# A change to a kernel

A Trainium2 kernel in Tile. Each change is traced through the code before it is run; then its result is given, and at the end why.

## The inputs

From the reference program:

~~~python
D_MODEL = 2048
BATCH = 1
SEQ = 256
DEPTH = 1
RET_HEADS = 4
RET_HEAD_DIM = 256
RET_WIDTH = RET_HEADS * RET_HEAD_DIM
RET_CHUNK = 128
RET_ROPE_THETA = 10000.0
MOBA_HEADS = 8
MOBA_HEAD_DIM = 128
MOBA_WIDTH = MOBA_HEADS * MOBA_HEAD_DIM
MOBA_BLOCK = 256
MOBA_TOPK = 3
MOBA_Q_CHUNK = 64
ROPE_THETA = 500000.0
ROT_DIM = MOBA_HEAD_DIM // 4
D_FF = 5632
CONV_WIDTH = 3
EPS = 1e-6
IN_SIZES = (RET_WIDTH, RET_WIDTH, RET_WIDTH, RET_WIDTH,
            MOBA_WIDTH, MOBA_WIDTH, MOBA_WIDTH,
            D_MODEL, D_MODEL)
IN_TOTAL = sum(IN_SIZES)
kernel_name = "hybrid_retention_moba_convffn"
_drawn_inputs = setup_inputs
def setup_inputs(seed: int = 0) -> dict:
    key = jax.random.key(seed)
    ks = jax.random.split(key, 14)
    f32 = jnp.float32
    def normal(k, shape, scale):
        return jax.random.normal(k, shape, f32) * scale
    def gain(k, shape):
        return 1.0 + 0.05 * jax.random.normal(k, shape, f32)
    return {
        "x": jax.random.normal(ks[0], (BATCH, SEQ, D_MODEL), f32),
        "attn_norm_w": gain(ks[1], (DEPTH, D_MODEL)),
        "w_in": normal(ks[2], (DEPTH, D_MODEL, IN_TOTAL), D_MODEL ** -0.5),
        "ret_norm_w": gain(ks[3], (DEPTH, RET_WIDTH)),
        "w_ret_up": normal(ks[4], (DEPTH, RET_WIDTH, D_MODEL), RET_WIDTH ** -0.5),
        "w_moba_up": normal(ks[5], (DEPTH, MOBA_WIDTH, D_MODEL), MOBA_WIDTH ** -0.5),
        "w_out": normal(ks[6], (DEPTH, D_MODEL, D_MODEL), D_MODEL ** -0.5),
        "ffn_norm_w": gain(ks[7], (DEPTH, D_MODEL)),
        "w_ffn_up": normal(ks[8], (DEPTH, D_MODEL, 2 * D_FF), D_MODEL ** -0.5),
        "conv_w": normal(ks[9], (DEPTH, CONV_WIDTH, 2 * D_FF), CONV_WIDTH ** -0.5),
        "conv_b": normal(ks[10], (DEPTH, 2 * D_FF), 0.01),
        "w_ffn_down": normal(ks[11], (DEPTH, D_FF, D_MODEL), D_FF ** -0.5),
        "final_norm_w": gain(ks[12], (D_MODEL,)),
    }
def setup_inputs(seed=0):
    import zlib
    import numpy as np
    out = dict(_drawn_inputs(seed))
    spreads = {}
    factors = {'ret_norm_w': 3.491, 'conv_b': 8.0}
    for name, (base, spread) in spreads.items():
        noise = np.random.default_rng([zlib.crc32(name.encode()), seed]).standard_normal(out[name].shape)
        drawn = base * np.exp(spread * noise) if base else spread * noise
        out[name] = __import__('jax').numpy.asarray(drawn.astype(out[name].dtype))
    for name, factor in factors.items():
        out[name] = (out[name] * factor).astype(out[name].dtype)
    return out
~~~

## The kernel

This version passes the check below. Parts that the changes do not touch are left out, as marked.

~~~python
import functools
from contextlib import ExitStack
import numpy as np
import concourse.bass as bass
import concourse.tile as tile
from concourse import mybir
from concourse._compat import with_exitstack
F32 = mybir.dt.float32
F32R = mybir.dt.float32r
AF = mybir.ActivationFunctionType
OP = mybir.AluOpType
AX = mybir.AxisListType
PSUM = bass.MemoryType.PSUM
P = 128
S = 256
NT = S // P
D = 2048
KD = D // P
RH, RD = 4, 256
MH, MD = 8, 128
DFF = 5632
NFB = DFF // P
CW = 512
# ... lines 24 to 26 left out
NVEC = V_CONV + 4 * 2 * NFB
RAW_BUFS, PART_BUFS = 4, 4
def pieces_in():
    rw, mw = RH * RD, MH * MD
    rq, rk, rv, rg = 0, rw, 2 * rw, 3 * rw
    mq = 4 * rw
    mk, mv = mq + mw, mq + 2 * mw
    gr = mq + 3 * mw
    gm = gr + D
    out = []
    for hg in range(2):
        for hp in range(2):
            h = 4 * hg + 2 * hp
            out.append(("mqk", h, [(b + MD * x, MD) for x in (h, h + 1) for b in (mk, mq)]))
            if hp == 0:
                out.append(("mv", hg, [(mv + CW * hg, CW)]))
    for hg in range(2):
        vg = [("rv", hg, [(rv + CW * hg, CW)]), ("rg", hg, [(rg + CW * hg, CW)])]
        qk = [("rqk", h, [(rk + RD * h, RD), (rq + RD * h, RD)]) for h in (2 * hg, 2 * hg + 1)]
        out += qk + vg if hg else vg + qk
    gates = [(("gr", c, [(gr + CW * c, CW)]), ("gm", c, [(gm + CW * c, CW)])) for c in range(D // CW)]
    return out, gates
def plan():
    first, gates = pieces_in()
    groups = [(k, n, "w_in", cols, D) for k, n, cols in first]
    for c in range(D // CW):
        for k, n, cols in gates[c]:
            groups.append((k, n, "w_in", cols, D))
        groups.append(("um", c, "w_moba_up", [(CW * c, CW)], MH * MD))
        groups.append(("ur", c, "w_ret_up", [(CW * c, CW)], RH * RD))
    for c in range(D // CW):
        groups.append(("wo", c, "w_out", [(CW * c, CW)], D))
    for f in range(0, NFB, 2):
        cols = [(b + P * x, P) for x in (f, f + 1) for b in (0, DFF)]
        groups.append(("up", f, "w_ffn_up", cols, D))
    for c in range(D // CW):
        groups.append(("dn", c, "w_ffn_down", [(CW * c, CW)], DFF))
    return groups
SEVEN = ((4, 5, 7, 8, 10, 11, 13, 14, 16, 17), (2, 3, 5, 6, 8, 9, 11, 12, 14, 15))
SEVEN_K = ((0, 1, 2, 3, 4, 5, 6, 7, 8, 9), (4, 5, 6, 7, 2, 3, 8, 9, 0, 1))
IN_PLACE = (4, 7, 10, 13, 16)
SUMS_IN_UP = (6, 10, 12, 16, 20, 24, 28, 32, 36, 38)
SUMS_FROM = {1: (2, "xb2"), 4: (4, "xb1"), 5: (3, "ua"), 6: (5, "xb1"), 7: (6, "q1"), 8: (7, "q1"), 10: (8, "wb"),
# ... lines 70 to 76 stand in the diff
    for i in range(n):
        k = where.index(i) if i in where else rest.pop(0)
        out.append((i in where, [(g, k) for g in first]))
    return out
def middle():
    out = []
    for c in range(D // CW):
        out += paired([("gr", c), ("gm", c)], SEVEN_GATES[c], KD // 2)
        for g in (("um", c), ("ur", c)):
            out += [(False, [(g, k), (g, k + 1)]) for k in (0, 2)]
    for p in range(2):
        out += paired([("wo", 2 * p), ("wo", 2 * p + 1)], SEVEN_OUT[p], KD // 2)
    return out
def down():
    out = []
    for p, where in enumerate(SEVEN):
        c = 2 * p
        rest = list(range(len(where), NFB // 4 * 2))
        for i in range(NFB // 2):
            if p == 1 and i == NFB // 2 - 4:
                for d in (c, c + 1):
                    out += [(False, [(rest[j], d), (rest[j + 1], d)]) for j in (0, 2)]
                break
            k = SEVEN_K[p][where.index(i)] if i in where else rest.pop(0)
            out.append((i in where, [(k, c), (k, c + 1)]))
    return out
@with_exitstack
def block(ctx: ExitStack, tc: tile.TileContext, a):
# ... lines 105 to 107 left out
    rp = ctx.enter_context(tc.tile_pool(name="rp", bufs=1, side="right"))
    wp = ctx.enter_context(tc.tile_pool(name="wp", bufs=1))
    wq = ctx.enter_context(tc.tile_pool(name="wq", bufs=1))
    ps = ctx.enter_context(tc.tile_pool(name="ps", bufs=1, space=PSUM))
    banks = ExitStack()
    spare = {"att": banks.enter_context(tc.tile_pool(name="psa", bufs=1, space=PSUM))}
# ... lines 114 to 122 stand in the diff
    wts = a["wts"]
    n_halves = wts.shape[0]
    at_half, order = {}, []
    for kind, n, _, _, rows in groups:
        at_half[kind, n] = sum(r for *_, r in groups[:len(at_half)]) // 256
    for kind, n, _, _, rows in groups:
        if kind == "gr" and n == 0:
            order += [at_half[g] + k for _, two in middle() for g, k in two]
        if kind == "up" or len(order) < at_half["gr", 0]:
# ... lines 132 to 158 stand in the diff
    def load(n, *some):
        if n < n_halves:
            if n not in raws:
                raws[n] = rp.tile([P, 2 * CW], F32, name="raw", bufs=RAW_BUFS)
            if n - 1 in ready:
                nc.sync.dma_start(raws[n][:, :CW], wts[order[n], :, :CW])
                nc.sync.dma_start(raws[n][:, CW:], differences[ready[n - 1], :, 3 * CW:])
# ... lines 166 to 171 stand in the diff
                parts[n] = [wp.tile([P, 2 * CW], F32R, name=x, bufs=PART_BUFS) for x in ("whi", "wlo")]
            for w in some or spans(n):
                split2(parts[n][0][:, w], parts[n][1][:, w], raws[n][:, w])
            if not some or some[0] == spans(n)[-1]:
                raws.pop(n)
                load(n + RAW_BUFS)
    def split2(hi, lo, full, scale=None):
        if scale is None:
            nc.scalar.activation(hi, full, AF.Copy)
            nc.vector.tensor_sub(lo, full, f32(hi))
        else:
            nc.scalar.activation(hi, full, AF.Copy, scale=scale)
            nc.vector.scalar_tensor_tensor(lo, full, scale, f32(hi), op0=OP.mult, op1=OP.subtract)
    stream, between = [], []
    def mm(out, a, b, to=between, **kw):
        to.append(lambda: nc.tensor.matmul(out, a, b, **kw))
# ... lines 188 to 199 left out
    def flip(out, full):
        between.append(lambda: nc.tensor.transpose(out, full, ident))
    def issue():
        middle = len(stream) // 2
        for one_mm in stream[:middle] + between + stream[middle:]:
# ... lines 205 to 211 left out
    def second_pair():
        if "up" not in spare:
            banks.close()
            spare.pop("att")
            spare["up"] = banks.enter_context(tc.tile_pool(name="psu", bufs=1, space=PSUM))
        return spare["up"].tile([P, 2, 512], F32, name="acc2", bufs=2)
    def pair(ap):
        return ap.rearrange("p (a t) -> p a t", a=2)
    def twice(ap):
        return ap[:, None, :].to_broadcast([ap.shape[0], 2, ap.shape[1]])
# ... lines 222 to 228 left out
    def across(r):
        t = att("across")
        for j in range(NT):
# ... lines 232 to 234 left out
    def spawn(task, *args, after=0):
        def stages():
            for _ in range(after):
                yield
            rest = task(*args)
            if rest is not None:
                yield from rest
        tasks.append(stages())
    def run_tasks():
        for g in list(tasks):
            try:
                next(g)
            except StopIteration:
                tasks.remove(g)
# ... lines 249 to 253 left out
    mhalf = sb.tile([P, NT], F32, name="mhalf")
    nc.gpsimd.memset(mhalf, -0.5)
    xtiles = []
    for i, n in enumerate((4, 4, 2, 6)):
        x = px.tile([P, n, 2, S], F32R, name=f"xb{i}", bufs=1)
        xtiles += [x[:, j:j + 2] for j in range(0, n, 2)]
    xb = [xtiles[k // 2][:, k % 2] for k in range(KD)]
    xh, xl = [[x[:, i, :] for x in xb] for i in range(2)]
    ot = {k: px.tile([P, 8, S], F32R, name="ot" + k) for k in ("rh", "rl", "mh", "ml")}
    orows = a["out"].rearrange("(t p) d -> p t d", p=P)
    xrows = a["x"].rearrange("(t p) d -> p t d", p=P)
    p0 = pool(right, "p0", "right")
    p1 = pool(left, "p1")
    k1 = {}
    big = {}
    xts, big["xt"] = {}, {}
    def load_x(k, n=4):
        if k % 8 == 0:
            x = big["xt"][k // 8] = wq.tile([P, 2, D // 2], F32, name="xt", tag=f"q{k // 8}", bufs=1)
# ... lines 273 to 275 left out
    def part_x(k):
        for j in range(k, min(k + 2, KD)):
            split2(xh[j], xl[j], xts[j // 4][:, j % 4, :], vec[:, V_ATTN + j:V_ATTN + j + 1])
            if k == 0:
                part(0, spans(0)[j])
    def setup():
        cst = {}
        def fetch(*names):
            for name in names:
                p = a[name].shape[0]
                cst[name] = p0.tile([p, a[name].shape[1]], F32, name=name)
                nc.sync.dma_start(cst[name], a[name])
        for _ in range(3):
            yield
        sums = p0.tile([P, NT, 2], F32, name="sums")
# ... lines 291 to 315 left out
        nc.vector.reduce_sum(ss, sums, axis=AX.X)
# ... lines 317 to 330 left out
    def keep_v(fulls, vh, vl):
        for t, full in enumerate(fulls):
            split2(vh[:, t], vl[:, t], full.rearrange("p (h d) -> p h d", h=vh.shape[2]), k1["r1"][:, t:t + 1])
    swap16 = [(i + 16) % 32 for i in range(32)]
    def summed(acc, name):
        full = p1.tile([P, 2, S], F32, name=name, tag="full", bufs=2)
# ... lines 337 to 339 left out
    def moba(full, h):
        sw = p1.tile([32, 2, S], F32, name="sw", tag="tmp", bufs=2)
        nc.vector.stream_shuffle(sw, full[:32], swap16)
        nc.vector.tensor_mul(full, full, twice(k1["mcos"]))
        nc.vector.tensor_mul(sw, sw, twice(k1["msin"]))
        nc.vector.tensor_add(full[:32], full[:32], sw)
        yield
        both = p1.tile([P, 2, 2, S], F32R, name="mkq", tag="kq", bufs=4)
        kh, kl = both[:, 0], both[:, 1]
        split2(kh, kl, full)
        yield
# ... lines 351 to 353 left out
        yield
        st = p1.tile([P, 3, 2], F32, name="st", bufs=2)
        pe = p1.tile([P, 384], F32, name="pe", bufs=2)
        rows = (slice(0, P), slice(P, 384))
        own = s[:, :512].rearrange("p (t k) -> p t k", k=S)[:, :, :P]
        nc.vector.tensor_add(own, own, twice(k1["mask"]))
        for t, w in enumerate(rows):
            nc.vector.tensor_reduce(st[:, 0, t:t + 1], s[:, w], axis=AX.X, op=OP.max, negate=True)
        nc.vector.tensor_scalar_mul(st[:, 1, :], st[:, 0, :], MD ** -0.5)
        yield
        for t, w in enumerate(rows):
            nc.scalar.activation(pe[:, w], s[:, w], AF.Exp, scale=MD ** -0.5, bias=st[:, 1, t:t + 1],
                                 accum_out=st[:, 2, t:t + 1])
        ri = p1.tile([P, 2], F32, name="ri", bufs=2)
        nc.vector.reciprocal(ri, st[:, 2, :])
        for t, w in enumerate(rows):
            nc.vector.tensor_scalar_mul(pe[:, w], pe[:, w], ri[:, t:t + 1])
        yield
# ... lines 372 to 375 left out
        yield
        th = p1.tile([P, 384], F32R, name="th", bufs=2)
        tl = p1.tile([P, 384], F32R, name="tl", bufs=2)
        split2(th, tl, pt[:, :384])
        yield
        o = att("o")
        vh, vl = now["mv", h // 4]
        v = [[x[:, t, h % 4, :] for x in (vh, vl)] for t in range(NT)]
        mm3(o[:, :S], *v[0], th[:, :S], tl[:, :S], True, False)
        mm3(o[:, P:S], *v[1], th[:, S:], tl[:, S:], False, True)
        yield
        split2(ot["mh"][:, h, :], ot["ml"][:, h, :], o[:, :S])
    def retention(fulls, h):
        hv = slice((h % 2) * RD, (h % 2 + 1) * RD)
        hs, ls = [], []
        for full in fulls:
            b = p1.tile([P, 2, S], F32, name="rb", tag="tmp", bufs=2)
            for i in range(2):
                nc.vector.tensor_mul(b[:, i, :], full[:, 1 - i, :], k1["rsin"][:, i, :])
            nc.vector.tensor_mul(full, full, twice(k1["rcos"]))
            nc.vector.tensor_add(full, full, b)
        yield
        for full in fulls:
            both = p1.tile([P, 2, 2, S], F32R, name="rkq", tag="kq", bufs=4)
            hs.append(both[:, 0])
            ls.append(both[:, 1])
            split2(hs[-1], ls[-1], full)
        yield
# ... lines 404 to 409 left out
        yield
        full = p1.tile([P, 384], F32, name="sd", tag="pe", bufs=2)
        nc.vector.tensor_mul(full[:, :S], s[:, :S], k1["decay"][:, h, :])
        rest = p1.tile([P, 2, P], F32, name="rest", bufs=1)
        nc.vector.tensor_mul(rest, pair(s[:, S:]), twice(k1["decay"][:, h, :P]))
        nc.vector.tensor_add(full[:, S:], rest[:, 0, :], rest[:, 1, :])
        yield
        th = p1.tile([P, 384], F32R, name="rth", tag="th", bufs=2)
        tl = p1.tile([P, 384], F32R, name="rtl", tag="tl", bufs=2)
        split2(th, tl, full)
        for _ in range(5 if h == 2 else 1):
            yield
        vh, vl = now["rv", h // 2]
        o = att("ro")
        v = [[x[:, t, h % 2, :] for x in (vh, vl)] for t in range(NT)]
        mm3(o[:, :RD], th[:, :P], tl[:, :P], *v[0], True, True)
        mm3(o[:, RD:], th[:, P:S], tl[:, P:S], *v[0], True, False)
        mm3(o[:, RD:], th[:, S:], tl[:, S:], *v[1], False, True)
        yield
        ss = p1.tile([P, NT], F32, name="rss", bufs=2)
        on = p1.tile([P, NT, RD], F32, name="on", **({"tag": "full", "bufs": 2} if h == 3 else {"bufs": 1}))
        for t in range(NT):
            nc.scalar.activation(on[:, t, :], o[:, t * RD:(t + 1) * RD], AF.Square, accum_out=ss[:, t:t + 1])
        r = rsqrt("rr", ss, RD)
        for _ in range(1 + h // 2):
            yield
        gate = now["rg", h // 2]
        for t in range(NT):
            nc.vector.scalar_tensor_tensor(on[:, t, :], o[:, t * RD:(t + 1) * RD], r[:, t:t + 1], gate[:, t, hv],
                                           op0=OP.mult, op1=OP.mult)
        yield
        tr = att("tr")
        for i in range(2):
            for t in range(NT):
                w = slice(i * P, (i + 1) * P)
                flip(tr[:, i * S + t * P:i * S + (t + 1) * P], on[:, t, w])
        yield
        ks = [(2 * h + i, tr[:, i * S:(i + 1) * S], vec[:, V_RET + 2 * h + i:V_RET + 2 * h + i + 1]) for i in range(2)]
        for k, full, w in ks:
            nc.scalar.activation(ot["rh"][:, k, :], full, AF.Copy, scale=w)
# ... lines 450 to 455 stand in the diff
                w = slice((2 * b + i) * P, (2 * b + i + 1) * P)
                for t in range(NT):
                    flip(two[b][:, i * S + t * P:i * S + (t + 1) * P], full[:, t, w])
        yield
        for b in range(2):
            k = 4 * c + 2 * b
# ... lines 462 to 467 stand in the diff
                    split2(xh[k + i], xl[k + i], two[b][:, i * S:(i + 1) * S],
                           vec[:, V_FFN + k + i:V_FFN + k + i + 1])
    def x2_half(pool_x, tag):
        return pool_x.tile([P, NT, 2 * CW], F32, name="x2", tag=tag, bufs=1)
    def x2_of(c, n=1):
        return big["x2"][c // 2][:, :, c % 2 * CW:(c % 2 + n) * CW]
    def squares(c):
        x2 = x2_of(c)
        for t in range(NT):
            nc.scalar.activation(big["junk"], x2[:, t, :], AF.Square, accum_out=big["ss2"][:, t, c:c + 1])
    def second_norm():
        ss = sb.tile([P, NT], F32, name="ss2t")
        nc.vector.reduce_sum(ss, big["ss2"], axis=AX.X)
        r = rsqrt("r2", ss, D)
        yield
        b = across(r)
        yield
        big["r2b"] = sb.tile([P, S], F32, name="r2b")
        nc.vector.tensor_copy(big["r2b"], b)
    def ffn_slot(f):
        if f < 8:
            return ot["rh"][:, f, :], ot["rl"][:, f, :]
        if f < 16:
            return ot["mh"][:, f - 8, :], ot["ml"][:, f - 8, :]
        return big["gh"][:, f - 16, :], big["gl"][:, f - 16, :]
    def ffn(acc, f):
# ... lines 494 to 497 left out
        nc.vector.tensor_mul(u[:, :, 2:], y, twice(big["r2b"]))
        yield
        cv = [vec[:, V_CONV + 4 * (f + j * NFB):V_CONV + 4 * (f + j * NFB) + 4] for j in range(2)]
# ... lines 501 to 506 left out
        yield
# ... lines 508 to 510 left out
        yield
        split2(*ffn_slot(f), g)
    def finish(acc, t, more):
# ... lines 514 to 520 left out
        if more is None:
# ... lines 522 to 524 left out
        for i, v in enumerate(pieces):
            nc.vector.tensor_add(v, more[i], v)
            sq = flat(big["got"][1])[:, (2 * t + i) * half:(2 * t + i + 1) * half]
# ... lines 528 to 547 left out
    def opened(kind, n):
        if kind in ("mv", "rv"):
            if kind == "mv":
                now[kind, n] = [ot["m" + x][:, 4 * n:4 * n + 4, :].rearrange("p h (t d) -> p t h d", t=NT) for x in "hl"]
            else:
                now[kind, n] = [ot["r" + x][:, 4 * n:4 * n + 4, :].rearrange("p (h t) d -> p t h d", t=NT) for x in "hl"]
        elif kind == "rg":
            now[kind, n] = p1.tile([P, NT, CW], F32, name="gate", bufs=1)
        if kind == "rv" and n == 1:
# ... lines 557 to 573 stand in the diff
            if kind == "mv":
                both = p1.tile([P, NT, CW], F32, name="vfull", tag="gate", bufs=1)
                fulls = [both[:, t, :] for t in range(NT)]
            else:
                fulls = [p1.tile([P, CW], F32, name="vfull", tag="full", bufs=2) for _ in range(NT)]
            for t, full in enumerate(fulls):
                nc.scalar.activation(full, acc[:, t, :], AF.Copy)
            spawn(keep_v, fulls, *now[kind, n], after=0 if kind == "rv" else 1 if n else 3)
        elif kind == "rg":
            for t in range(NT):
                nc.scalar.activation(now[kind, n][:, t, :], acc[:, t, :], AF.Silu, scale=k1["r1"][:, t:t + 1])
        elif kind == "mqk":
            for x, t in enumerate((acc, more)):
                spawn(moba, summed(t, "mfull"), n + x, after=5 + x if n == 0 else 2 * x)
        elif kind == "rqk":
            spawn(retention, [summed(t, "rfull") for t in (acc, more)], n)
        elif kind == "up":
# ... lines 591 to 596 stand in the diff
                big["wb"] = pf.tile([P, 2, CW], F32, name="room", tag="wb", bufs=1)
                ua, ub = (pf.tile([P, n * S + 4], F32, name=x, bufs=1) for x, n in (("ua", 4), ("ub", 6)))
                y1, u1 = ua[:, :2 * S], ua[:, 2 * S:]
                u0, y0 = ub[:, :2 * S + 4], ub[:, 2 * S + 4:4 * S + 4]
# ... lines 601 to 607 left out
    idle = p1.tile([P, 2, S], F32, name="idle", tag="tmp", bufs=2)
    nc.vector.memset(idle[:, 0, :], 0.0)
    t = att("idle")
    for _ in range(5):
# ... lines 612 to 627 left out
    def wide_products(accs, k0, halves, nk, blocks):
        tiles = [(k0 + 2 * h + j, hl, b, slice(j * CW + b * P, j * CW + (b + 1) * P))
                 for h, hl in enumerate(halves) for j in range(2) for b in blocks]
        for kt, (hi, _), b, w in tiles:
            mm(accs[b], hi[:, w], xb[kt], start=kt == 0, stop=False, to=stream)
        for kt, (_, lo), b, w in tiles:
            mm(accs[b][:, :S], lo[:, w], xh[kt], start=False, stop=kt == nk - 1, to=stream)
    def seven_parts(n, tt, th, tl):
        r, q = raws.pop(n), raws.pop(n + 1)
        b11, b21, b12, b22 = r[:, :CW], r[:, CW:], q[:, :CW], q[:, CW:]
        for i in range(2):
            parts[n + i] = [wp.tile([P, 2 * CW], F32R, name=x, bufs=PART_BUFS) for x in ("whi", "wlo")]
        nc.vector.tensor_sub(tt[0], b22, b21)
        nc.vector.tensor_sub(b22, b22, b12)
        nc.vector.tensor_sub(tt[1], b12, tt[0])
# ... lines 643 to 655 stand in the diff
        f = 2 * k
        if kind in ("gr", "gm"):
            return [xtiles[k][:, :, x, :] for x in range(2)]
        if kind in ("um", "ur", "wo"):
            tiles = [big["m" + x][f // 4] if kind == "wo" else ot[kind[1] + x] for x in "hl"]
            if kind == "wo":
                f %= 4
            return [x[:, f:f + 2, :] for x in tiles]
        if f < 16:
            x = "rm"[f // 8]
            return ot[x + "h"][:, f % 8:f % 8 + 2, :], ot[x + "l"][:, f % 8:f % 8 + 2, :]
        return big["gh"][:, f - 16:f - 14, :], big["gl"][:, f - 16:f - 14, :]
    def sums_tile(pool_k, tag):
        return pool_k.tile([P, 2, 4, P], F32R, name="s", tag=tag, bufs=1)
    def gate_sums(k):
        if k % 2 == 0:
            big.setdefault("sums", []).append(wq.tile([P, 2, 2, 4, P], F32R, name="s", tag=f"q{k // 2}", bufs=1))
        return big["sums"][k // 2][:, k % 2]
    def seven_sums(k, out, kind="dn"):
        ah, al = two_blocks(k, kind)
        room = big["room"]
        x, sums = room[0].rearrange("p (k t) -> p k t", k=2), room[1].rearrange("p (i t) -> p i t", i=4)
        nc.vector.tensor_add(x, f32(ah), f32(al))
        nc.vector.tensor_add(sums[:, 0, :], x[:, 0, P:], x[:, 1, P:])
        nc.vector.tensor_sub(sums[:, 2, :], x[:, 1, P:], x[:, 1, :P])
        nc.vector.tensor_sub(sums[:, 1, :], sums[:, 0, :], x[:, 1, :P])
        nc.vector.tensor_sub(sums[:, 3, :], x[:, 0, :P], sums[:, 1, :])
        big["s", kind, k] = out
        hi, lo = out[:, 0], out[:, 1]
        nc.scalar.activation(hi, sums, AF.Copy)
        nc.vector.tensor_sub(lo, sums, f32(hi))
    def get_sums(k, tag):
        if tag in ("xb1", "q1"):
            if k % 2 == 0:
                big[tag] = (px if tag == "xb1" else wq).tile([P, 2, 2, 4, P], F32R, name="s", tag=tag, bufs=1)
            s = big[tag][:, k % 2]
        else:
            s = sums_tile(px if tag == "xb2" else big["pf"], tag)
        big["s", "dn", k] = s
        nc.sync.dma_start(f32(s).rearrange("p a i t -> p (a i t)"), sums_kept[k])
    def get_differences(j):
        n = sevens[j] if j < len(sevens) else None
        if n in ready:
            nc.sync.dma_start(flat(big["got"][j % 2]), differences[ready[n], :, :3 * CW])
    def split_differences(j, th, tl):
        split2(th, tl, big["got"][j % 2])
        get_differences(j + 2)
    def seven_products(xs, sums, t124, accs, halves):
# ... lines 704 to 707 left out
        ss = [[sums[:, x, i, :] for x in range(2)] for i in range(4)]
        t1, t2, t4 = t124
# ... lines 710 to 712 left out
    def plain_products(two, xs_of, accs, halves):
        some = []
        for (k, j), (hi, lo) in zip(two, halves):
            xs = xs_of(k)
            for kk in range(2):
                w = slice(kk * CW, (kk + 1) * CW)
                some += [(accs.bank((t, j)), functools.partial(accs.edges, (t, j)),
                          *(x[:, kk, t * P:(t + 1) * P] for x in xs), hi[:, w], lo[:, w]) for t in range(NT)]
        all3(some)
    class Banks:
        def __init__(self, main, extra, slots):
            self.main, self.extra, self.left = main, extra, {}
            for seven, two in slots:
                keys = [(0, 0), (0, 1), (1, 0), "e0", "e1", "e2", "e3"] if seven else [
                    (t, j) for j in two for t in range(NT) for _ in range(2)]
# ... lines 728 to 730 left out
        def bank(self, key):
            if isinstance(key, str):
# ... lines 733 to 741 left out
    def gathered(banks_of, c, v):
        e = [banks_of.bank(f"e{i}") for i in range(4)]
        (x11, x12), (x21, x22) = [[x2_of(c + j)[:, t, :] for j in range(2)] for t in range(NT)]
        nc.scalar.activation(v, e[2], AF.Copy)
        nc.vector.tensor_add(x11, e[0], x11)
        nc.vector.tensor_add(v, e[0], v)
        nc.vector.tensor_add(x12, x12, v)
        nc.vector.tensor_add(x12, e[1], x12)
        yield
        nc.vector.tensor_add(v, e[3], v)
        nc.vector.tensor_add(x21, x21, v)
        nc.vector.tensor_add(x22, x22, v)
        nc.vector.tensor_add(x22, e[1], x22)
    def gates_gathered(banks_of, sr, sm):
        e = [banks_of.bank(f"e{i}") for i in range(4)]
        nc.scalar.activation(sr[:, 0, :], e[0], AF.Copy)
        nc.vector.tensor_add(sm[:, 0, :], e[2], sr[:, 0, :])
        nc.vector.tensor_add(sr[:, 1, :], e[3], sm[:, 0, :])
        nc.vector.tensor_add(sm[:, 1, :], e[1], sr[:, 1, :])
        nc.vector.tensor_add(sm[:, 0, :], e[1], sm[:, 0, :])
    def gates_done(banks_of, sr, sm):
        for j, out in enumerate((sr, sm)):
            for t in range(NT):
                nc.vector.tensor_add(out[:, t, :], banks_of.bank((t, j)), out[:, t, :])
                nc.scalar.activation(out[:, t, :], out[:, t, :], AF.Sigmoid, scale=k1["r1"][:, t:t + 1])
    def times(two, out):
        for t in range(NT):
            nc.vector.tensor_mul(out[:, t, :], two[t], out[:, t, :])
    def summed_up(two, c):
        for t in range(NT):
            x2 = x2_of(c)[:, t, :]
            nc.vector.tensor_add(x2, two[t], x2)
# ... lines 774 to 782 stand in the diff
            if out:
                q = i - 48
            kind = two[0][0][0]
            if i == 0:
                at = Banks([fa, fb], [], [(sv, (0, 1)) for sv, _ in slots[i:i + 8]])
            elif i == 4:
                z = [att("z") for _ in range(4)]
                fc, r = z[:2], [z[3], z[2]]
                at.extra = [fc[0], *r, fc[1]]
            elif not out and q == 0:
                at = Banks([fa, fb], [fc[0], *r, fc[1]], [(sv, (0, 1)) for sv, _ in slots[i:i + 8]])
            elif not out and q in (8, 10):
                at = Banks([r if q == 8 else fa], [], [(False, (0, 0))] * 2)
            elif out and q % 8 == 0:
                at = Banks(*(([fc, r], fa + fb) if q else ([fa, fb], fc + r)),
# ... lines 798 to 803 stand in the diff
            if out and q in (3, 4, 8, 9):
                h, t = q // 8, (q - 3) % 5
                nc.sync.dma_start(big["x2"][h][:, t, :], xrows[:, t, 2 * CW * h:2 * CW * (h + 1)])
            if out and q % 8 == SEVEN_OUT[q // 8][-1] + 2:
                for _ in gather:
                    pass
                if q > 8:
                    turned = [flips(x2_of(j), bank, j, False)
                              for j, bank in enumerate((fa, fb))]
                    for g in turned:
                        next(g)
            elif out and q == 15:
                for g in turned:
                    for _ in g:
                        pass
            elif not out and q == SEVEN_GATES[c][-1] + 1:
                gates_gathered(at, sr, sm)
# ... lines 821 to 839 stand in the diff
                nc.vector.tensor_add(sr, sr, sm)
                last_sr = sr
# ... lines 842 to 853 stand in the diff
                        spawn(flips, last_sr, fc, c - 1, True)
                elif q == 10:
                    times(r, sm)
                if q == 7:
# ... lines 858 to 864 stand in the diff
                        summed_up(bank, j)
                        spawn(squares, j, after=1)
            run_tasks()
            halves = [parts.pop(2 * slot + h) for h in range(2)]
            if seven:
                k = two[0][1]
                seven_products(two_blocks(k, kind), big["s", "wo" if out else "gr", k], t124, at, halves)
            else:
# ... lines 873 to 881 stand in the diff
        for j in (2, 3):
            spawn(squares, j)
        spawn(second_norm, after=1)
        return slot
    def added(acc, c, squares=True):
        x3 = x2_of(c)
        nc.vector.tensor_add(x3, acc, x3)
        if squares:
            yield
            for t in range(NT):
                nc.scalar.activation(acc[:, t, :], x3[:, t, :], AF.Square, accum_out=big["ss3"][:, t, c:c + 1])
    def weighted(c, n):
        x3 = x2_of(c, n)
        wf = big["wf"][:, c * CW:(c + n) * CW]
        nc.vector.tensor_mul(x3, x3, wf[:, None, :].to_broadcast([P, NT, n * CW]))
    def down_slots(slot):
        slots = down()
# ... lines 899 to 905 stand in the diff
        done = 0
        for i, (seven, where) in enumerate(slots):
            p, q = divmod(i, per)
            if p == 0 and q == 3:
                tiles[1] = [second_pair(), second_pair()]
            if q == 0:
                at = Banks([two_of(x) for x in tiles[p]], [], [
                    (sv, [d - 2 * p for _, d in two]) for sv, two in slots[p * per:(p + 1) * per - 2 * p]])
            if q == 3 - p:
                at.extra = [y for x in tiles[1 - p] for y in two_of(x)]
            n = 2 * (slot + 1)
            next_seven = i + 1 < len(slots) and slots[i + 1][0]
# ... lines 918 to 924 stand in the diff
                part(n + 1)
                if next_seven and not seven:
                    split_differences(done, th, tl)
            if i == 3:
                big["got"][1] = big["pf"].tile([P, 3, CW], F32, name="got", tag="ub", bufs=1)
                get_differences(1)
            if i in SUMS_FROM:
                get_sums(*SUMS_FROM[i])
            if p == 0 and q == 1:
                big["x2"] = [x2_half(px, "xb0"), None]
            if i in RELOADS:
                h, t = divmod(RELOADS.index(i), 2)
                if h and not t:
                    big["x2"][1] = x2_half(px, "xb1")
                nc.sync.dma_start(big["x2"][h][:, t, :], orows[:, t, 2 * CW * h:2 * CW * (h + 1)])
            if q == SEVEN[p][-1] + 1:
                spawn(gathered, at, 2 * p, v)
            if p == 1 and q == WEIGHTS_AT:
                big["wf"] = wq.tile([P, NT, 2 * CW], F32, name="wf", tag="q1", bufs=1)
# ... lines 944 to 954 left out
            halves = [parts.pop(2 * slot + h) for h in range(2)]
            if seven:
                k = where[0][0]
                seven_products(two_blocks(k), big["s", "dn", k], t124, at, halves)
                issue()
            elif p == 1 and q >= per - 2:
                if q == per - 2:
                    held = list(zip(where, halves))
                else:
                    held += zip(where, halves)
                    for t in range(NT):
                        acc = tiles[0][t][:, 0, :]
                        whole = len(held) - t
                        for h, ((k, d), (hi, lo)) in enumerate(held[:whole]):
# ... lines 969 to 973 left out
                        for (k, d), (hi, lo) in held[whole:]:
                            for b, out in enumerate(ends):
# ... lines 976 to 981 left out
            else:
                plain_products([(k, d - 2 * p) for k, d in where], two_blocks, at, halves)
                issue()
            if next_seven and seven:
                split_differences(done, th, tl)
            done += next_seven
            slot += 1
            if p == 0 and q == per - 1:
                assert not tasks, len(tasks)
                for d in range(2):
                    spawn(added, tiles[0][d], d)
    def products(kind, n, act, accs, kc, halves, tokens, nk):
        if len(accs) == 4:
            if kind == "up" and n > 0:
                wide_products(accs, 4 * kc, halves, nk, range(4))
            elif slot < 3:
                for h in range(2):
                    wide_products(accs, 4 * kc + 2 * h, halves[h:h + 1], nk, range(4))
            else:
                for blocks in ((0, 1), (2, 3)):
                    wide_products(accs, 4 * kc, halves, nk, blocks)
            return
        for h, (hi, lo) in enumerate(halves):
            for j in range(2):
                kt = 4 * kc + 2 * h + j
                begin, end = kt == 0, kt == nk - 1
                xs = [x[kt] for x in act]
                w = slice(j * CW, (j + 1) * CW)
                for t in tokens:
                    tok = slice(t * P, (t + 1) * P)
# ... lines 1012 to 1017 stand in the diff
        if kind in ("gr", "gm", "um", "ur", "wo", "dn"):
            continue
        nk = rows // P
        act = opened(kind, n)
        two_banks = second_pair if kind == "up" and n % 4 else first_pair
        acc = two_banks()
        accs = [acc[:, t, :] for t in range(NT)]
        more = two_banks() if kind in ("mqk", "rqk", "up") else None
        if more is not None:
            accs += [more[:, t, :] for t in range(NT)]
        for kc in range(nk // 4):
# ... lines 1029 to 1035 stand in the diff
            if kind == "up" and n == 2:
                h, t = divmod(kc, 2)
                nc.sync.dma_start(orows[:, t, 2 * CW * h:2 * CW * (h + 1)], big["x2"][h][:, t, :])
            if kind == "up" and n in SUMS_IN_UP and kc in (1, 3):
                k = SUMS_IN_UP.index(n)
                if kc == 3:
                    nc.sync.dma_start(sums_kept[k], f32(big["s4"]).rearrange("p a i t -> p (a i t)"))
                else:
# ... lines 1044 to 1058 stand in the diff
            slot += 1
        closed(kind, n, acc, more)
    assert slot == down_at and not makers
    big["t"] = px.tile([P, 6, CW], F32R, name="t", tag="xb3", bufs=1)
    down_slots(slot)
    assert not tasks and not between
    right.close()
    left.close()
    banks.close()
def stream(inputs):
    out = []
    for _, _, name, cols, rows in plan():
        w = inputs[name].reshape(rows, -1)
        w = np.concatenate([w[:, c:c + n] for c, n in cols], axis=1)
        out.append(w.reshape(rows // 256, 2, P, CW).transpose(0, 2, 1, 3).reshape(-1, P, 2 * CW))
# ... lines 1074 to 1093 left out
def kernel(**inputs):
# ... lines 1095 to 1101 left out
    conv = conv.reshape(4, 2 * NFB, P).transpose(2, 1, 0).reshape(P, -1)
    ins = {
        "wts": stream(arr),
        "x": x,
        "xT": x.T.reshape(KD, P, S).transpose(1, 0, 2),
# ... lines 1107 to 1122 left out
~~~

## The check

Each version is built for the chip and then run in the instruction-level simulator with its race detector on. The run must end, and the outputs must be finite and agree with the reference within bounds. A version can fail by a data race, a semaphore race, a deadlock, NaN or inf, wrong values, a read of memory that it has not written, or a refusal by the build. The simulator fills memory that was never written with NaN and refuses most reads of bytes that still belong to an earlier tile. Tile gives a tile its slot at its first write; tiles of one tag take their slots in the order in which the code first writes them, while other ready work may be reordered; a deadlock over slots is found when the kernel is built. The race detector takes semaphore waits and drains, with what follows from them, as order. Queue order serves between TensorE's matmuls and transposes, except in the row-tile case below; on another engine it does not order a compute instruction's write after an earlier compute instruction's read, whatever the distance. It also counts as data races, when nothing orders them, two engines on one PSUM bank and 32-partition quadrant, reads included; two matmuls from different row tiles of one tiling mode into one bank and quadrant; and two Pool instructions in which different Q7 cores both read or both write the same 16 partitions, the cores being counted from each operand's start partition. A wait on an engine's compute instruction covers its earlier compute instructions. Most reads of SBUF or PSUM bytes last written under another tensor's name are refused, padding included.

## Change 1, to the kernel above

~~~diff
--- before.py
+++ after.py
@@ -70,7 +70,9 @@
              11: (9, "wa"), 31: (0, "xb2"), 32: (1, "ua")}
 RELOADS, WEIGHTS_AT = (9, 12, 33, 34), 11
 PAD = 8
-SEVEN_GATES, SEVEN_OUT = ((4, 6), (0, 2, 4, 6), (0, 2, 4, 6), (0, 2, 4, 6)), ((3, 5), (2, 4))
+SEVEN_GATES, SEVEN_OUT = ((4, 5, 6),) + ((0, 2, 4, 5, 6),) * 3, ((3, 5), (2, 4))
+GATES_AT, SUMS_AT_ONCE = 56, (4, 14, 16, 26, 28, 38, 40)
+PREPARED_AT = (6, 7, 19, 23, 27, 31, 34, 35, 39, 43, 47)
 def paired(first, where, n):
     rest = list(range(len(where), n))
     out = []
@@ -114,9 +116,11 @@
     px = ctx.enter_context(tc.tile_pool(name="px", bufs=1))
     left, right = ExitStack(), ExitStack()
     dr = ctx.enter_context(tc.tile_pool(name="dr", bufs=1, space=bass.MemoryType.DRAM))
+    above = ExitStack()
     ctx.enter_context(tc.manual_schedule())
     def pool(stack, name, side="left"):
         return stack.enter_context(tc.tile_pool(name=name, bufs=1, side=side))
+    rt = pool(above, "rt", "right")
     def f32(ap):
         return ap.bitcast(F32)
     raws, parts = {}, {}
@@ -132,27 +136,30 @@
             order += range(at_half[kind, n], at_half[kind, n] + rows // 256)
     order += [at_half["dn", c] + k for _, two in down() for k, c in two]
     down_at = n_halves // 2 - NFB
-    ready = [i for i, (seven, _) in enumerate(down()) if seven and i not in IN_PLACE]
-    ready = {2 * (down_at + i): j for j, i in enumerate(ready)}
+    ready = [GATES_AT + i for i, (seven, two) in enumerate(middle())
+             if seven and two[0][0][0] == "gr" and i not in SUMS_AT_ONCE]
+    assert len(ready) == len(PREPARED_AT)
+    ready += [down_at + i for i, (seven, _) in enumerate(down()) if seven and i not in IN_PLACE]
+    ready = {2 * i: j for j, i in enumerate(ready)}
     differences = dr.tile([len(ready), P, 4 * CW], F32, name="differences")
     sums_kept = dr.tile([len(SUMS_IN_UP), P, 2 * CW], F32, name="sums_kept")
     def flat(tile):
         return tile.rearrange("p a b -> p (a b)")
-    def make_ready(j):
+    def make_ready(j, b, waits):
         n = next(n for n, i in ready.items() if i == j)
-        b = wq.tile([P, 4, CW], F32, name="b", tag=f"q{j % 2}", bufs=1)
-        for h in range(2):
-            nc.sync.dma_start(flat(b[:, 2 * h:2 * h + 2, :]), wts[order[n + h]])
-        for _ in range(3):
-            yield
-        nc.vector.tensor_sub(b[:, 1:4:2, :], twice(b[:, 3, :]), b[:, 1:3, :])
-        yield
-        nc.vector.tensor_sub(b[:, 2, :], b[:, 2, :], b[:, 1, :])
-        yield
-        nc.vector.tensor_sub(b[:, 0, :], b[:, 0, :], b[:, 2, :])
-        yield
-        yield
-        nc.sync.dma_start(differences[j], flat(b))
+        def fetch():
+            for h in range(2):
+                nc.sync.dma_start(flat(b[:, 2 * h:2 * h + 2, :]), wts[order[n + h]])
+        steps = [
+            fetch,
+            lambda: nc.vector.tensor_sub(b[:, 1:4:2, :], twice(b[:, 3, :]), b[:, 1:3, :]),
+            lambda: nc.vector.tensor_sub(b[:, 2, :], b[:, 2, :], b[:, 1, :]),
+            lambda: nc.vector.tensor_sub(b[:, 0, :], b[:, 0, :], b[:, 2, :]),
+            lambda: nc.sync.dma_start(differences[j], flat(b))]
+        for step, wait in zip(steps, waits + (0,)):
+            step()
+            for _ in range(wait):
+                yield
     def spans(n):
         step = CW if n < 1 else 2 * CW
         return [slice(c, c + step) for c in range(0, 2 * CW, step)]
@@ -166,6 +173,21 @@
                 return
             for w in some or spans(n):
                 nc.sync.dma_start(raws[n][:, w], wts[order[n], :, w])
+    got = []
+    def get_gate(j):
+        if j < len(PREPARED_AT):
+            if j < 2:
+                got.append(rt.tile([P, 4, CW], F32, name="got", tag=("pa", "pb")[j], bufs=1))
+            nc.sync.dma_start(flat(got[j % 2][:, :3, :]), differences[j, :, :3 * CW])
+    def split_gate(n, th, tl):
+        j = ready[n]
+        full = got[j % 2][:, :3, :]
+        if isinstance(th, list):
+            for i in range(3):
+                split2(th[i], tl[i], full[:, i, :])
+        else:
+            split2(th, tl, full)
+        get_gate(j + 2)
     def part(n, *some):
         if n < n_halves:
             if n not in parts:
@@ -450,6 +472,13 @@
         for k, full, w in ks:
             nc.vector.scalar_tensor_tensor(ot["rl"][:, k, :], full, w, f32(ot["rh"][:, k, :]),
                                            op0=OP.mult, op1=OP.subtract)
+    def renew_x():
+        x = px.tile([P, 6, 2, S], F32R, name="xb3", bufs=1)
+        for j in range(3):
+            xtiles[5 + j] = x[:, 2 * j:2 * j + 2]
+        for k in range(10, KD):
+            xb[k] = xtiles[k // 2][:, k % 2]
+            xh[k], xl[k] = xb[k][:, 0, :], xb[k][:, 1, :]
     def flips(full, two, c, gates):
         for b in range(2):
             for i in range(2):
@@ -462,6 +491,7 @@
             if gates:
                 if len(big["mh"]) == c:
                     big["mh"].append(big["pm"].tile([P, 4, S], F32R, name="mgh3", tag="room", bufs=1))
+                    big["ml"].append(big["pm"].tile([P, 4, S], F32R, name="mgl3", tag="g4", bufs=1))
                 split2(*(big["m" + x][c][:, 2 * b:2 * b + 2, :] for x in "hl"), pair(two[b]))
             else:
                 for i in range(2):
@@ -557,17 +587,17 @@
             right.close()
             big["pg"] = pool(right, "pg", "right")
         return xh, xl
-    def gated():
-        return [big["pg"].tile([P, NT, CW], F32, name="s" + x, bufs=1 + (x == "r")) for x in "rm"]
+    def gated(c):
+        return [big[pg].tile([P, NT, CW], F32, name=name, bufs=1) for pg, name in (
+            ("pg" if c % 2 == 0 else "pg2", f"sr{c % 2}"), ("pg", "sm"))]
     def middle_pool():
         assert not tasks, len(tasks)
         left.close()
         pm = big["pm"] = pool(left, "pm")
+        big["pg2"] = pool(right, "pg2", "right")
         for x in "hl":
-            big["m" + x] = [pm.tile([P, 4, S], F32R, name=f"mg{x}{c}") for c in range(4 - (x == "h"))]
+            big["m" + x] = [pm.tile([P, 4, S], F32R, name=f"mg{x}{c}") for c in range(3)]
         big["room"] = two_of(pm.tile([P, 2, CW], F32, name="room"))
-        big["tt"] = pm.tile([P, 3, CW], F32, name="tt")
-        big["junk"] = pm.tile([P, CW], F32, name="junk")
         big["th"], big["tl"] = (pm.tile([P, 3, CW], F32R, name="t" + x) for x in "hl")
     def closed(kind, n, acc, more):
         if kind in ("mv", "rv"):
@@ -591,6 +621,8 @@
             if n == 0:
                 assert not tasks, len(tasks)
                 left.close()
+                right.close()
+                above.close()
                 pf = big["pf"] = pool(left, "pf")
                 big["gh"], big["gl"] = (pf.tile([P, NFB - 16, S], F32R, name="g" + x) for x in "hl")
                 big["s4"] = sums_tile(pf, "wa")
@@ -643,13 +675,16 @@
         nc.vector.tensor_sub(tt[2], b11, tt[1])
         split2(*parts[n], r)
         split2(*parts[n + 1], q)
-        if isinstance(th, list):
+        if len(tt) == 3:
+            th, tl = [turned_round(x if isinstance(x, list) else three(x)) for x in (th, tl)]
             for one in zip(th, tl, tt):
                 split2(*one)
         else:
             split2(th, tl, tt[3])
         for i in range(2):
             load(n + i + RAW_BUFS)
+    def turned_round(x):
+        return [x[1], x[2], x[0]]
     def three(tile):
         return [tile[:, x, :] for x in range(3)]
     def two_blocks(k, kind="dn"):
@@ -774,9 +809,10 @@
     def middle_slots(slot):
         slots = middle()
         fa, fb = two_of(first_pair()), two_of(first_pair())
-        sr, sm = gated()
+        sr, sm = gated(0)
         t124 = [two_of(p1.tile([P, 2, CW], F32R, name="t", tag="kq", bufs=4)) for _ in range(3)]
         th, tl = [list(x) for x in zip(*t124)]
+        t124 = turned_round(t124)
         for i, (seven, two) in enumerate(slots):
             c, q = divmod(i, 12)
             out = i >= 48
@@ -798,6 +834,9 @@
                            [(sv, (0, 1)) for sv, _ in slots[i:i + 8]])
             if out and q == 3:
                 right.close()
+                po = pool(right, "po", "right")
+                big["junk"] = po.tile([P, CW], F32, name="junk")
+                v = po.tile([P, CW], F32, name="v")
                 big["x2"] = [x2_half(wq, f"q{i}") for i in range(2)]
                 for k in ("ss2", "ss3"):
                     big[k] = sb.tile([P, NT, 4 + (k == "ss3")], F32, name=k)
@@ -821,19 +860,22 @@
             if i == 8:
                 middle_pool()
                 th, tl = big["th"], big["tl"]
-                t124 = list(zip(three(th), three(tl)))
+                t124 = turned_round(list(zip(three(th), three(tl))))
             n = 2 * (slot + 1)
             if q == 0 and seven:
                 times(r, sr)
-            if i + 1 < len(slots) and slots[i + 1][0]:
-                if i < 8:
-                    tt = [p1.tile([P, CW], F32, name="tt", tag=x, bufs=2) for x in ("tmp", "tmp", "full")]
+            if i + 1 < len(slots) and slots[i + 1][0] and n not in ready:
+                if out:
+                    tt = got[0][:, :3, :]
+                    tt = turned_round(three(tt)) + [tt]
                 else:
-                    tt = three(big["tt"]) + [big["tt"]]
+                    tt = [got[0][:, 3, :], got[1][:, 3, :], big["room"][0]]
                 seven_parts(n, tt, th, tl)
             else:
                 part(n)
                 part(n + 1)
+                if n in ready and not seven:
+                    split_gate(n, th, tl)
             if i and q == 0:
                 if not seven:
                     times(r, sr)
@@ -842,12 +884,15 @@
                 if out:
                     spawn(flips, sr, fc, c - 1, True, after=1)
                 else:
-                    sr, sm = gated()
+                    sr, sm = gated(c)
             if not out:
-                if c == 1 and q == 2:
-                    seven_sums(3, big["sums"][1][:, 1], "gr")
+                if c == 0 and q in (1, 9, 10):
+                    k = (1, 9, 10).index(q) + 2
+                    seven_sums(k, gate_sums(k) if k < 4 else sums_tile(big["pm"], "g4"), "gr")
                 if c == D // CW - 1 and q >= 10:
-                    seven_sums(q - 10, sums_tile(big["pm"], f"s{q - 8}"), "wo")
+                    if q == 10:
+                        big["out"] = px.tile([P, 3, 2, 4, P], F32R, name="s", tag="xb3", bufs=1)
+                    seven_sums(q - 10, big["out"][:, q - 10], "wo")
                 if q == 8:
                     gates_done(gates, sr, sm)
                     if c:
@@ -858,7 +903,7 @@
                     gates = at
             else:
                 if q % 8 == SEVEN_OUT[q // 8][-1] + 1:
-                    gather = gathered(at, q // 8 * 2, big["pm"].tile([P, CW], F32, name="v", bufs=1))
+                    gather = gathered(at, q // 8 * 2, v)
                     next(gather)
                 if q == 8:
                     for j, bank in enumerate((fa, fb)):
@@ -873,9 +918,12 @@
                 js = (0, 0) if two[0][0] == two[1][0] else (0, 1)
                 plain_products([(k, j) for (_, k), j in zip(two, js)], lambda k: two_blocks(k, kind), at, halves)
             issue()
+            if n in ready and seven:
+                split_gate(n, th, tl)
             slot += 1
             if not out and q == 11:
                 r, fa, fb, fc = fa, fb, fc, r
+        renew_x()
         for j, bank in ((2, fc), (3, r)):
             summed_up(bank, j)
             spawn(flips, x2_of(j), bank, j, False, after=j - 2)
@@ -899,7 +947,7 @@
         per = len(slots) // 2
         tiles = [[first_pair(), first_pair()], None]
         th, tl = [big["t"][:, x:x + 3, :] for x in (0, 3)]
-        t124 = [list(zip(three(th), three(tl)))[x] for x in (1, 2, 0)]
+        t124 = turned_round(list(zip(three(th), three(tl))))
         room = wq.tile([P, 4, CW], F32, name="got", tag="q0", bufs=1)
         v = room[:, 3, :]
         big["got"] = [room[:, :3, :], None]
@@ -918,7 +966,7 @@
             if next_seven and n not in ready:
                 assert not seven
                 full = big["got"][done % 2]
-                seven_parts(n, [three(full)[x] for x in (1, 2, 0)] + [full], th, tl)
+                seven_parts(n, turned_round(three(full)) + [full], th, tl)
                 get_differences(done + 2)
             elif i + 1 < len(slots):
                 part(n)
@@ -1012,6 +1060,9 @@
                     mm3(accs[t], xs[0][:, tok], xs[1][:, tok], hi[:, w], lo[:, w], begin, end, to=stream)
     sevens = [2 * (down_at + i) for i, (seven, _) in enumerate(down()) if seven]
     slot, makers = 0, []
+    fetched_at = {}
+    for j, at in enumerate(PREPARED_AT):
+        fetched_at[max(at - 3, PREPARED_AT[j - 2] + 2 if j > 1 else 0)] = j
     for kind, n, _, _, rows in groups:
         if kind == "gr" and n == 0:
             slot = middle_slots(slot)
@@ -1029,7 +1080,7 @@
             for h in range(2):
                 part_x(4 * slot + 4 + 2 * h)
                 part(2 * slot + 2 + h)
-            if kind == "rg" and n == 1 and kc > 0:
+            if kind == "rg" and n == 1 and kc in (1, 2):
                 if kc == 1:
                     big["room"] = [p1.tile([P, CW], F32, name="room", tag=x, bufs=2) for x in ("tmp", "full")]
                 seven_sums(kc - 1, gate_sums(kc - 1), "gr")
@@ -1044,15 +1095,24 @@
                     big["room"] = two_of(big["wb"])
                     seven_sums(k, big["s4"])
             run_tasks()
+            if slot in fetched_at:
+                j = fetched_at[slot]
+                b = rt.tile([P, 4, CW], F32, name="b", tag=("pa", "pb")[j % 2], bufs=1)
+                makers.append(make_ready(j, b, (PREPARED_AT[j] - slot, 0, 0, 1)))
             if kind == "up":
                 j, at = divmod(2 * n + kc - 8, 5)
+                j += len(PREPARED_AT)
                 if at == 0 and j in ready.values():
-                    makers.append(make_ready(j))
-                for one in list(makers):
-                    if next(one, makers) is makers:
-                        makers.remove(one)
-                if n == NFB - 2 and kc > 1:
-                    get_sums(kc - 2, ("wb", "wa")[kc - 2])
+                    b = wq.tile([P, 4, CW], F32, name="b", tag=f"q{(j - len(PREPARED_AT)) % 2}", bufs=1)
+                    makers.append(make_ready(j, b, (3, 1, 1, 2)))
+            for one in list(makers):
+                if next(one, makers) is makers:
+                    makers.remove(one)
+            if slot == GATES_AT - 1:
+                get_gate(0)
+                get_gate(1)
+            if kind == "up" and n == NFB - 2 and kc > 1:
+                get_sums(kc - 2, ("wb", "wa")[kc - 2])
             halves = [parts.pop(2 * slot + h) for h in range(2)]
             products(kind, n, act, accs, kc, halves, range(NT), nk)
             issue()
~~~

### Trace

1. Inventory, in diff order.
- SEVEN_GATES grows; GATES_AT, SUMS_AT_ONCE and PREPARED_AT are new.
- Pool `rt` (right side, stack `above`) is new.
- `ready` also covers gate slots, so `differences` grows. `make_ready` takes `b` and `waits`.
- `get_gate`/`split_gate` use tags pa, pb.
- `renew_x` re-allocates xb3. `mgl3` shares tag g4.
- `gated(c)` puts sr1 in `pg2`. `pm` loses tt, junk and two tiles' worth of room; `po` holds junk and v.
- `above.close()` at up 0. `turned_round` reorders the three differences.
- `middle_slots` gets new tt, sums and out tiles.
- The main loop changes: gate makers, the j offset for the up makers, `get_gate` at slot 55.

2. Counts. Sevens in the gate slots are 4,5,6; 12,14,16,17,18; 24,26,28,29,30; 36,38,40,41,42. Removing SUMS_AT_ONCE leaves 5,6,12,17,18,24,29,30,36,41,42, which is 11 and equals len(PREPARED_AT). The first groups are 14 of 4 slots, so 56 is right. The assert holds.

3. Is the order of the differences consistent? `make_ready` holds b = [b11, b21, b12, b22]. It gives b[1]=b22-b21, b[3]=b22-b12, b[2]=b12-b[1], b[0]=b11-b[2]; that is [tt2, tt0, tt1, rest]. `turned_round` returns [x1, x2, x0], so t1 is tile 1. `split_gate` copies index to index, and `seven_parts` with three tiles turns th and tl before the zip, so tt0 lands on th[1]. With four entries `tt[3]` is the whole tile in stored order. All paths agree.

4. Gate makers. The keys max(at-3, PREPARED_AT[j-2]+2) are 3,4,16,20,24,28,31,33,36,40,44, all distinct. For j=0 the fetch is at 3, the subtractions at 6, the store at 7. For j=7 (tag pb) the fetch is at 33, and j=5 stored at 32. For j=10 the fetch is at 44, subtractions at 47, store at 48. `get_gate(0)` at slot 55 comes later, so `differences` is written before it is read. The earliest reload through `load` belongs to slot 61. Closed.

5. Scratch for `seven_parts` before a gate. `tt = [got[0][:, 3, :], got[1][:, 3, :], big["room"][0]]`: each is written by a subtraction before being read, and the DMA fills only :3. At i=3 room is still the p1 tiles of tags tmp and full. The h=3 `on` (tag full, two slots) comes next after room in that tag on the printed stages, taking the other slot. No later p1 tile takes those tags before `middle_pool` closes p1, since the old tt tiles are gone.

6. Sums. c=0 uses k=0,1,2 at slots 4,5,6; k=2 is made at slot 1. k=3 and 4 are made at slots 9 and 10 with the pm room, used at 17 and 18. g4 is last read at slot 42; `mgl3` is first written in the flips spawned at 48. Sizes match at 4096 bytes.

7. xb3. `big["out"]` takes xb3 at c=3 q=10, after the last gate slot that reads xtiles (q=7). It is 3·1024·4 = 12288 bytes, as is the old tile. Its last reader is slot 60. `renew_x` then rebinds k=10..15, and the flips for c=2 and 3, spawned afterwards, write k=8..15. Every read in `up` finds written bytes.

8. Pools. `right.close()` at out q=3 closes pg and pg2. The last flips on sr run at q=1 and q=2, so their reads precede it. rt lies beneath and is closed after po. The space total cannot be formed, because several tile sizes are on omitted lines.

9. The up makers. The code is now `j, at = divmod(2 * n + kc - 8, 5)`, `j += len(PREPARED_AT)`, `if at == 0 and j in ready.values()`. Does a negative j still fall out? For n=0, kc=0..2 the argument is -8,-7,-6, giving at=2,3,4. For n=0, kc=3 it is -5: divmod is (-1, 0). Before the change j=-1 was not in `ready.values()`. Now j = -1+11 = 10, which is the last gate difference, so the test passes. For n=2 the argument is -4..-1 with at=1..4: nothing. At n=4, kc=0, j=11 begins as meant.

10. What the extra maker does. The tile is `wq.tile(... tag=f"q{(j - len(PREPARED_AT)) % 2}", bufs=1)`; (-1) % 2 = 1, so tag q1. Its first write is `fetch`, run in the same slot by `next(one, makers)`: two `nc.sync.dma_start` into b.

11. Who holds q1 then? `big["x2"] = [x2_half(wq, f"q{i}") for i in range(2)]` gave q1 to x2's second half at out q=3. That tile is still to be read: `if kind == "up" and n == 2: ... nc.sync.dma_start(orows[:, t, ...], big["x2"][h][:, t, :])` with h=1 at kc=2 and 3. Those reads come in code three and four slots groups later than the fetch (n=0, kc=3 against n=2, kc=2).

12. Correction to step 11: the distance is three slots to kc=2 and four to kc=3. The fetch cannot take its slot until x2's last reader has finished, and that reader is a DMA on the same sync queue, behind the fetch in code order. `tc.manual_schedule()` is in force. The loads of raw weights that up needs are on that queue too. The fetch waits for the store, and the store stands behind the fetch.

13. Could something dissolve this? If the scheduler let the store overtake, the extra maker would only rewrite differences[10] with equal values, long after its readers, and the result would be right. The name manual_schedule speaks for code order, under which the cycle is certain. Overwriting x2 early would instead need a slot handed over before its readers, which Tile's releases do not do.

14. Remaining places. v and junk in po are defined at q=3, before gathered at q=6 and squares later; tasks are asserted empty before closing. New operands are F32 or F32R SBUF tiles, with PSUM reads unchanged.

15. Weighing: the arithmetic and the gate preparation hold up. The j offset admits j=10 at up n=0, kc=3, asking for q1 while x2's second half is still awaited by later stores. The forecast is a deadlock over the slot, found at the build; the residual doubt is reordering that would make the extra work harmless.

Verdict before the run: it deadlocks (chance of passing: 8 in 100).

### Result

The version deadlocked.

~~~text
DeadlockException: Deadlock detected!
Tile b_6159 (needed by I-6160, InstDMACopy from kernel.py::152) is waiting for a slot of tag 'q1' of pool 'wq' (bufs=1); all of that tag's slots are held by x2_5422.
If the tiles on a line above must be live at the same time, raise bufs= for their tag or give some of them another tag.
  line 1179, in kernel: with tile.TileContext(nc) as tc:
~~~

## Trying a fix

Steps 9 to 12 found this fault. The message's `b_6159` is the tile of the stray j=10 maker at up n=0, kc=3; I-6160 is its first fetch DMA, waiting for tag `q1` of `wq`; `x2_5422` is x2's second half. One repair is to keep gate indices out of the up makers.

~~~diff
--- before.py
+++ after.py
@@ -1103,5 +1103,5 @@
                 j, at = divmod(2 * n + kc - 8, 5)
                 j += len(PREPARED_AT)
-                if at == 0 and j in ready.values():
+                if at == 0 and j >= len(PREPARED_AT) and j in ready.values():
                     b = wq.tile([P, 4, CW], F32, name="b", tag=f"q{(j - len(PREPARED_AT)) % 2}", bufs=1)
                     makers.append(make_ready(j, b, (3, 1, 1, 2)))
~~~

At n=0, kc=3 the index 10 is below 11, so no tile asks for q1 there. The first up maker is j=11 at n=4, kc=0, after the n=2 stores of x2 in code; j=11 to 25 keep their old spacing and end before the last up slot. No tile or operand is added. The residual risk is a fault the deadlock hid, chiefly in the reused scratch or sums tiles; the printed orders of those look sound. Chance of passing: 80 in 100.

The patched version passed the check.

The pass confirms that the added `j >= len(PREPARED_AT)` cures the fault and that no second fault hid behind it. Nothing is given up: entry 10 is still prepared in the `w_in` slots, and the FFN makers still start at j=11. No overlap is lost and no order is added. The printed code shows no other place to mend. The patched version was not run on a chip.

## Why change 1 failed

The deciding rule: a tile gets its slot at its first write, with bufs=1 the slot is free only after the last reader of the tile that holds it, and under `tc.manual_schedule()` a first write that waits holds up everything written after it on its engine, so it deadlocks if such a reader stands behind it there. Here those readers stand later in the code than the new first write, on the same sync queue.

Before the change the index was -1, which no value of `ready` matched, so the membership test also served as the lower bound.

On a chip. The build stops while the instructions are being ordered, so no program exists and nothing reaches a chip.

The trace in hindsight. The forecast was right, by the real cause. Step 9 decided it, by running negative arguments of divmod through the new offset; steps 10 to 12 found the tag, its holder and the blocked queue. Their numbers hold when recounted, as do steps 2 and 4.

Step 1 is imprecise in "two tiles' worth of room": besides tt and junk, `pm` loses `mgl3` as a tile of its own, `v` and the s2 and s3 tags, gains `g4`, and keeps `room`. Nothing rested on it.

The result settles step 13's doubt: no reordering let the stores overtake. Step 8 left the space total open on omitted lines; the patched version passed, so space was no fault.

To carry over. When an offset is added to an index that a membership test filtered, run the loop over the trips where the raw index is negative: after the shift they may fall on entries just added, and claim a single-slot tag whose holder still has readers later in the order.
